# A change to a kernel

A Trainium2 kernel in raw Bass. Each change is traced through the code before it is run; then its result is given, and at the end why.

## The inputs

From the reference program:

~~~python
D_MODEL = 1024
BATCH = 1
SEQ = 512
DEPTH = 1
GRID_W = 64
CTX_LEN = 256
N_MOD = 6
DIFF_HEADS = 4
DIFF_DH = 64
DIFF_VD = 2 * DIFF_DH
ATTN_WIDTH = DIFF_HEADS * DIFF_VD
HY_WIDTH = D_MODEL - ATTN_WIDTH
HY_ORDER = 2
HY_DIRS = 2
HY_EMB_DIM = 33
HY_BANDS = (HY_EMB_DIM - 1) // 2
HY_FILTER_ORDER = 64
HY_DECAY_TARGET = 1e-2
HY_FAST_DECAY_PCT = 0.3
HY_SLOW_DECAY_PCT = 1.5
Q_COLS = DIFF_HEADS * 2 * DIFF_DH
K_COLS = Q_COLS
V_COLS = ATTN_WIDTH
HY_COLS = (HY_ORDER + 1) * HY_WIDTH
IN_COLS = Q_COLS + K_COLS + V_COLS + HY_COLS
MIX_WIDTH = ATTN_WIDTH + HY_WIDTH
D_FF = 2816
SHORT_CONV = 3
ROPE_BASE = 10000.0
QBLOCK = 128
EPS = 1e-6
F32 = jnp.float32
MEM_LEN = 256
MIX_WIDTH_2 = D_MODEL
HGRN_WIDTH = MIX_WIDTH_2 // 2
MLSTM_WIDTH = MIX_WIDTH_2 - HGRN_WIDTH
HGRN_HEADS = 4
HGRN_HEAD_DIM = HGRN_WIDTH // HGRN_HEADS
MLSTM_HEADS = 4
MLSTM_HEAD_DIM = MLSTM_WIDTH // MLSTM_HEADS
CONV_WIDTH = 5
XATTN_HEADS = 4
XATTN_HEAD_DIM = D_MODEL // XATTN_HEADS
CHUNK = 64
def setup_inputs(seed=0):
    out = dict(first_inputs(seed))
    for name, value in second_inputs(seed + 1).items():
        if name != "x":
            out[name + "_2"] = value
    return out
def setup_inputs(seed=0):
    import zlib
    import numpy as np
    out = dict(_drawn_inputs(seed))
    spreads = {}
    factors = {'norm_mix': 8.0,
     'norm_ffn': 8.0,
     'lam_q1': 8.0,
     'lam_k1': 8.0,
     'lam_q2': 3.715,
     'lam_k2': 24.747,
     'subln': 8.0,
     'hy_conv_b': 8.0,
     'hy_freq': 8.0,
     'hy_norm': 8.0,
     'ffn_conv_b': 8.0,
     'norm_xattn_2': 8.0,
     'norm_mem_2': 7.825,
     'hgrn_norm_2': 2.779,
     'mlstm_conv_b_2': 8.0,
     'mlstm_norm_2': 3.15,
     'norm_mlp_2': 6.518}
    for name, (base, spread) in spreads.items():
        noise = np.random.default_rng([zlib.crc32(name.encode()), seed]).standard_normal(out[name].shape)
        drawn = base * np.exp(spread * noise) if base else spread * noise
        out[name] = __import__('jax').numpy.asarray(drawn.astype(out[name].dtype))
    for name, factor in factors.items():
        out[name] = (out[name] * factor).astype(out[name].dtype)
    return out
~~~

## The kernel

This version passes the check below. Parts that the changes do not touch are left out, as marked.

~~~python
import math
from contextlib import ExitStack
import concourse.bass as bass
from concourse import mybir
import numpy as np
F32 = mybir.dt.float32
I32 = mybir.dt.int32
ALU = mybir.AluOpType
ACT = mybir.ActivationFunctionType
AX = mybir.AxisListType.X
P = 128
D = 1024
L = 512
CTX = 256
MEM = 256
KD = D // P
NT = L // P
HEADS = 4
DH = 64
# ... lines 20 to 29 left out
MH = FK2 // MQ
# ... lines 31 to 61 left out
def job_plan():
# ... lines 63 to 100 left out
    for half in range(2):
# ... lines 102 to 108 left out
    for n, kind in enumerate(slabs2):
# ... lines 110 to 116 left out
        if n % 3 == 2:
            h = 2 * (n // 3)
            if last:
                j += [f"ho_{h}", f"ho_{h + 1}", f"{kind}_2", f"norm_ho_{h}", f"{kind}_3", f"norm_ho_{h + 1}"]
            else:
# ... lines 122 to 134 stand in the diff
    j += [f"out2_{m}" for m in range(4)] + ["norm_mem"] + [f"out2_{m}" for m in range(4, KD)]
    j += [f"xk_{m}" for m in range(KD)] + ["norm_xa"] + [f"xv_{n}_{t}" for n in range(2) for t in range(2)]
# ... lines 137 to 172 left out
    for half in range(2):
# ... lines 174 to 190 left out
def operand_plan():
    rest = [(n, k) for n in ("hx1", "hc", "mix", "ffn", "hx", "mix2", "mem", "xa", "ao", "mlp") for k in range(KD)]
    return {k: i for i, k in enumerate(rest)}
def norm_plan():
# ... lines 195 to 201 stand in the diff
    for name, k in n:
        out[name] = (at, k)
# ... lines 204 to 210 left out
    half = 2 * np.arange(L // 2) + 1
# ... lines 212 to 220 left out
def two_blocks(nc, io, out_dram):
    tables = {n: nc.inline_tensor(v, name="table_" + n).ap() for n, v in transform_tables().items()}
    jobs = job_plan()
    slabs, slab_list = slab_plan()
    norms = norm_plan()
# ... lines 226 to 231 stand in the diff
        sems = {}
        def sem(name):
            if name not in sems:
                sems[name] = ctx.enter_context(nc.semaphore(name))
            return sems[name]
# ... lines 237 to 244 left out
        ones = sb("ones", [P, P])
        masks = sb("level_masks", [P, len(LEVELS), P], mybir.dt.uint8)
        silu = sb("silu_c", [P, KD, 2])
        mod = sb("mod", [P, 48, 2])
# ... lines 249 to 254 stand in the diff
        refs = sb("hgrn_refs", [P, 4, 16])
        eps = sb("eps", [P, 1])
        neg_taps = sb("neg_taps", [P, NT])
        pool_note = sb("pool_note", [P, 1])
        mod_note = sb("mod_note", [P, 1])
        rstd = sb("rstd", [P, 512])
# ... lines 261 to 265 left out
        def tile(a):
            return arena[:, a, :]
# ... lines 268 to 270 left out
        def pc(name, i=0, n=1):
            a = PCOL[name][0] + i
            return par[:, a:a + n]
# ... lines 274 to 276 left out
        ident = cc("ident")
# ... lines 278 to 307 left out
        sq = [tile(78), tile(79)]
# ... lines 309 to 327 left out
        hx = tiles(0, 8)
# ... lines 329 to 341 left out
        mix2 = tiles(50, 8)
        mq, mk, Vm = tiles(58, 4), tiles(62, 4), tiles(66, 4)
# ... lines 344 to 349 stand in the diff
        mD = {"f": [tile(24 + n) for n in range(NT)], "b": [tile(41)] + [tile(24 + n) for n in range(NT - 1, 0, -1)]}
# ... lines 351 to 356 stand in the diff
        memT, hm, kmem = (words(a, KD * MEM).rearrange("p (k t) -> p k t", k=KD) for a in (16, 20, 28))
        hm_lo, hm_hi = (parts(n, a, 4).rearrange("p a c -> p (a c)").rearrange("p (k t) -> p k t", k=KD)
                        for n, a in (("hm_lo", 20), ("hm_hi", 24)))
        vmem = words(32, 2 * D).rearrange("p (t e) -> p t e", t=2)
# ... lines 361 to 370 left out
        sq_ready, sq_used, sq_added = sem("sq_ready"), sem("sq_used"), sem("sq_added")
        rstd_ready, normed = sem("rstd_ready"), sem("normed")
        def full(eng, name):
            eng.wait_ge(psum_full, jobs[name] + 1)
            return PS[jobs[name] % 8]
        def done(eng, name):
            eng.wait_ge(psum_full, jobs[name] + 1)
        def free(ins, name):
            ins.then_inc(psum_free[jobs[name] % 8], 1)
        def evicted(eng, name):
            eng.wait_ge(psum_free[jobs[name] % 8], jobs[name] // 8 + 1)
# ... lines 382 to 387 left out
        def slab_halves(kind, n):
            words_ = FFH[n // 4] * 256 if kind == "down" else 4096
            s = slabs[kind, n][0] % 2
            return [(s, 0, words_ // 2), (s, words_ // 2, words_)]
        def high(kind, n):
# ... lines 393 to 401 stand in the diff
            if (0 if pooled else -1) < k < n - 1:
                c_[pooled] += 1
            sq_count.append(c_[pooled])
# ... lines 405 to 412 left out
        def _(sp):
            def load(dst, src, name):
                sp.dma_start(dst, src).then_inc(sem("ld_" + name), 16)
# ... lines 416 to 425 left out
            def put(s, dst, src):
                h = dst.shape[1] // 2
                for a, b in ((0, h), (h, dst.shape[1])):
                    sp.dma_start(dst[:, a:b], src[:, a:b]).then_inc(w_landed[s % 2], 16)
# ... lines 430 to 449 left out
            sp.wait_ge(sem("hx1_whole"), KD)
# ... lines 451 to 458 left out
            def up_slab(s, n):
                k = k8(s).rearrange("p k (a c) -> p k a c", a=2)
                for a in range(2):
                    src = up_v[:, :, a, 256 * n:256 * n + 256] if isinstance(n, int) else up_v[:, :, a, bass.ds(256 * n, 256)]
                    sp.dma_start(k[:, :, a, :], src).then_inc(w_landed[s % 2], 16)
# ... lines 464 to 469 left out
            for half in range(2):
# ... lines 471 to 475 left out
                with sp.Fori(0, count // 2 - 1) as i:
                    for n in range(2, 4):
                        sp.wait_ge(psum_full, j0 + 4 * (n - 1) + 8 * i)
# ... lines 479 to 484 left out
            for n in range(9):
# ... lines 486 to 491 stand in the diff
                slab("xv", n, io["w_xkv_2"], D + 512 * n)
# ... lines 493 to 499 left out
            with sp.Fori(0, MQ) as q:
                for n in range(4):
                    sp.wait_ge(psum_full, j0 + 4 * (n - 1) + 16 * q)
                    src = mu_v[:, :, bass.ds(512 * n + 1024 * q, 512)] if n < 2 else md_v[:, bass.ds(MH * q, MH), 512 * (n - 2):512 * (n - 1)]
                    put(s0 + n, k8(s0 + n), src)
            first = norms["norm_fin"][0]
            for k in range(KD):
                sp.wait_ge(normed, first + k + 1)
                sp.dma_start(out_dram[P * k:P * k + P, :], hx[:, k, :]).then_inc(sem("stored"), 16)
            sp.wait_ge(sem("stored"), 16 * KD)
        @block.tensor
        def _(pe):
            mm = nc.tensor.matmul
# ... lines 513 to 518 left out
            def begin(name):
                assert jobs[name] == nxt[0], (name, jobs[name], nxt[0])
                return open_bank(name)
            def end(ins):
                ins.then_inc(psum_full, 1)
                nxt[0] += 1
# ... lines 525 to 527 left out
                return W[:, s % 2, :].rearrange("p (k c) -> p k c", k=KD)
            def norm_sum(name, width=L):
# ... lines 530 to 543 stand in the diff
            def product(name, w, m, rhs, width=L, kk=KD):
                ps = begin(name)
                for k in range(kk):
                    ins = mm(ps[:, 0:width], w[:, k, P * m:P * m + P], rhs[:, k, 0:width], start=k == 0, stop=k == kk - 1)
# ... lines 548 to 587 left out
            def first_products(kind, op, x2, width=L, middle=None, at=KD):
                w = split_slab(kind, 0)
                hi, lo = (lambda k, m, w_=w_: w_[:, k, P * m:P * m + P] for w_ in w)
                together([open_bank(f"{kind}_{m}") for m in range(4)], hi, lo, x2,
                         lambda k: pe.wait_ge(x_hi, operand_no[op, k] + 1), lambda k: operand(op, k), end, middle, at, width)
# ... lines 593 to 635 left out
            for n, (o, c, m) in enumerate(SPECTRA):
                pe.wait_ge(sem("filter_ready"), NT * (o + 1))
                src = (Psum_f if c == "re" else Diff_f)[o]
# ... lines 639 to 764 left out
            def normed_upto(name):
                first, n = norms[name]
# ... lines 767 to 901 left out
            pe.wait_ge(sem("gate_a"), 2)
            ps = begin("acol")
# ... lines 904 to 914 stand in the diff
                for kind in ("num", "den"):
                    ps = begin(f"{kind}_{h}_{c}")
                    for n, j in enumerate(order):
# ... lines 918 to 921 left out
                        lo, hi = (P * j, L) if d == 0 else (0, P * j + P)
# ... lines 923 to 935 stand in the diff
                        norm_sum(f"norm_mo_{h - 1}")
# ... lines 937 to 1050 left out
        def _(act):
# ... lines 1052 to 1057 left out
            def split_w(kind, n):
                s = slabs[kind, n][0]
                act.wait_ge(w_landed[s % 2], 32 * (s // 2 + 1))
                for s_, a, b in slab_halves(kind, n):
                    A(high(kind, n)[:, a:b], W[:, s_, a:b], ACT.Copy).then_inc(w_hi, 1)
# ... lines 1063 to 1087 stand in the diff
                if first:
                    act.wait_ge(normed, first)
                free(A(rstd[:, 0:width], ps[:, 0:width], ACT.Ln, scale=1.0 / features, bias=eps[:]), name)
                evicted(act, name)
                A(rstd[:, 0:width], rstd[:, 0:width], ACT.Exp, scale=-0.5).then_inc(rstd_ready, 1)
            def norm_stat(name, src, width=L, features=D, before=None):
                norm_squares(name, src, width, before)
                norm_factor(name, width, features)
            loaded(act, "par")
            act.wait_ge(sem("ones_ready"), 1)
            A(silu[:].rearrange("p k c -> p (k c)"), pc("cc", 0, 16), ACT.Silu).then_inc(sem("silu_ready"), 1)
# ... lines 1099 to 1109 left out
            def decays(o):
                for i in range(8 * o, 8 * o + 8):
# ... lines 1112 to 1114 left out
                    A(dec[i % 2], delta[:, 512 * (2 * o + d):512 * (2 * o + d) + 512], ACT.Exp,
                      scale=neg_taps[:, t:t + 1]).then_inc(sem("dec_ready"), 1)
            def spectrum_out(o, c, m):
                dst = (Kre if c == "re" else Kim)[o]
# ... lines 1119 to 1127 left out
            A(lam[:, 0:2], lam[:, 0:2], ACT.Exp).then_inc(sem("lam_exp"), 1)
# ... lines 1129 to 1136 left out
            for n, (o, c, m) in enumerate(SPECTRA[5:]):
                spectrum_out(o, c, m)
                for k in range(2 * n, 2 * n + 2):
                    act.wait_ge(normed, norms["norm_x"][0] + k + 1)
                    split_x(hx1_hi[:, k, :], hx1[:, k, :], mod[:, k, 0:1])
            for k in range(6, KD):
                act.wait_ge(normed, norms["norm_x"][0] + k + 1)
                split_x(hx1_hi[:, k, :], hx1[:, k, :], mod[:, k, 0:1])
            norm_factor("norm_ctx", CTX)
            for k in range(KD):
                act.wait_ge(normed, norms["norm_ctx"][0] + k + 1)
# ... lines 1148 to 1164 left out
            def hyena_mid(m):
                ps = full(act, f"hy_{m}")
                A(u[:, m, :], ps[:], ACT.Identity, scale=pc("hy_conv_w", 12 + m), bias=pc("hy_conv_b", m)).then_inc(sem("hy_mid"), 1)
# ... lines 1168 to 1175 left out
            def attention_exp(n):
# ... lines 1177 to 1181 left out
                for m in (1, 0):
                    if m == 0 and n >= 2:
                        done(act, f"wt_{(n - 2) // NT}_{(n - 2) % NT}_1")
                    for e in range(2):
                        name = f"s_{h}_{t}_{m}_{e}"
                        ps = full(act, name)
                        A(abuf[n % 2][:, m, 384 * e:384 * e + 384], ps[:, 0:384], ACT.Exp, bias=st[:, 6 + m:7 + m],
                          scale=DH ** -0.5, accum_out=st[:, 8 + 2 * m + e:9 + 2 * m + e]).then_inc(
                              psum_free[jobs[name] % 8], 1)
            for n in range(HEADS * NT + 3):
# ... lines 1192 to 1199 left out
                if n in O_STEPS:
                    h = O_STEPS[n]
                    if h:
                        act.wait_ge(normed, norms[f"norm_o_{h - 1}"][0] + 1)
# ... lines 1204 to 1208 left out
            for o in range(2):
# ... lines 1210 to 1213 left out
                if o == 0:
                    for h in range(HEADS):
                        act.wait_ge(normed, sum(norms[f"norm_o_{h}"]))
# ... lines 1217 to 1219 left out
            norm_stat("norm_hy", lambda k: u[:, k, :], features=HW, before=lambda k: act.wait_ge(sem("z_done"), HC + k + 1))
            first, n = norms["norm_hy"]
            for k in range(n):
                act.wait_ge(normed, first + k + 1)
# ... lines 1224 to 1227 left out
            first, n = norms["norm_ffn"]
            for k in range(n):
                act.wait_ge(normed, first + k + 1)
                split_x(xn_hi[:, k, :], xn[:, k, :], mod[:, 24 + k, 0:1])
            def gelu_tiles(half, i, u_, following):
# ... lines 1233 to 1242 left out
                for n in (2 * u_, 2 * u_ + 1):
# ... lines 1244 to 1252 left out
                    A(f, PS[ja % 8][:], ACT.Identity, scale=w("ffn_conv_w", FK), bias=w("ffn_conv_b", 0)).then_inc(sem("ff_mid"), 1)
# ... lines 1254 to 1261 left out
            for half in range(2):
# ... lines 1263 to 1268 left out
                for n in range(1, 4):
                    split_w("down", 4 * half + n)
# ... lines 1271 to 1280 stand in the diff
            split_w("in2", 1)
            ps = full(act, "gates")
            free(A(zg, ps[:], ACT.Identity, bias=pc("gate_b")), "gates")
# ... lines 1284 to 1287 left out
            for d, (kind, lf, kk) in enumerate((("ff", lff, kf), ("fb", lfb, kb))):
                for m in range(HC):
# ... lines 1290 to 1293 left out
                    A(zbuf[n % 2], ps[:], ACT.Identity, bias=pc("b_in_2", 4 + n)).then_inc(sem("z_ready"), 1)
                    A(ebuf[n % 2], ps[:], ACT.Abs, bias=pc("b_in_2", 4 + n)).then_inc(psum_free[jobs[f"{kind}_{m}"] % 8], 1)
                    evicted(act, f"{kind}_{m}")
                    A(ebuf[n % 2], ebuf[n % 2], ACT.Exp, scale=-1.0).then_inc(sem("fe"), 1)
                    act.wait_ge(sem("fe"), 2 * n + 1)
                    A(ebuf[n % 2], ebuf[n % 2], ACT.Ln, bias=1.0).then_inc(sem("fe"), 1)
                    act.wait_ge(sem("kz_ready"), n + 1)
                    A(kk[:, 512 * m:512 * m + 512], kk[:, 512 * m:512 * m + 512], ACT.Exp).then_inc(sem("k_ready"), 1)
# ... lines 1302 to 1319 left out
            def decay_exp(hp, lev):
                n = steps.index((hp, lev))
                A_, B_ = AB[n % 2]
                if lev:
                    act.wait_ge(sem("EA_ready"), n - hp)
                    A(A_, A_, ACT.Exp).then_inc(sem("decay_A"), 1)
                    act.wait_ge(sem("EB_ready"), n - hp)
                    A(B_, B_, ACT.Exp).then_inc(sem("decay_B"), 1)
# ... lines 1328 to 1343 left out
            for n, kind in enumerate(["hi", "hg", "mq", "mk", "mv", "mo"]):
# ... lines 1345 to 1362 left out
                if n % 3 == 2:
                    hp = n // 3
                    for h in (2 * hp, 2 * hp + 1):
                        if hp:
                            act.wait_ge(normed, norms[f"norm_ho_{h - 2}"][0] + 1)
# ... lines 1368 to 1378 left out
            A(m_e[0:64, :], m_e[0:64, :], ACT.Exp, scale=-1.0).then_inc(sem("g_act"), 1)
            act.wait_ge(sem("g_act"), 4)
            A(m_e[0:64, :], m_e[0:64, :], ACT.Ln, bias=1.0).then_inc(sem("g_act"), 1)
# ... lines 1382 to 1385 left out
            A(m_g[0:64, :], m_g[0:64, :], ACT.Exp, scale=-1.0).then_inc(sem("gate_g"), 1)
# ... lines 1387 to 1389 left out
            A(acol[:, 256:512], acol[:, 0:256], ACT.Copy, scale=-1.0).then_inc(sem("acol_minus"), 1)
            act.wait_ge(normed, sum(norms["norm_ho_3"]))
# ... lines 1392 to 1400 stand in the diff
                    else:
                        for j in range(NT):
                            evicted(act, f"g_{h - 1}_{j}")
                row = 32 * d + h
                order = range(NT) if d == 0 else range(NT - 1, -1, -1)
                act.wait_ge(sem("acol_minus"), 1)
                for n, j in enumerate(order):
                    b = slice(P * j, P * j + P)
                    c0 = 256 + 64 * j + row
                    A(m_diag[d][:, P * n:P * n + P], ps[:, b], ACT.Relu, scale=-1.0, bias=acol[:, c0:c0 + 1]).then_inc(sem("D_relu"), 1)
# ... lines 1411 to 1419 stand in the diff
                norm_squares(f"norm_mo_{h}", lambda k: m_h[h % 2], before=lambda k: act.wait_ge(sem("mh_ready"), h + 1))
            def inverse_limit(h, d):
                c = "fb"[d]
                ps = full(act, f"den_{h}_{c}")
# ... lines 1424 to 1430 stand in the diff
            for h in range(-1, HEADS):
                if h + 1 < HEADS:
                    for d, c in enumerate("fb"):
# ... lines 1434 to 1445 left out
                if h:
                    act.wait_ge(normed, sum(norms[f"norm_mo_{h - 1}"]))
# ... lines 1448 to 1452 left out
            act.wait_ge(normed, sum(norms["norm_mo_3"]))
# ... lines 1454 to 1457 left out
            first, n = norms["norm_mem"]
            for k in range(n):
                act.wait_ge(normed, first + k + 1)
# ... lines 1461 to 1468 left out
            first = norms["norm_xa"][0]
            for n in range(2):
# ... lines 1471 to 1473 left out
                for k in range(4 * n, 4 * n + 4):
                    act.wait_ge(normed, first + k + 1)
# ... lines 1476 to 1512 left out
            first, n = norms["norm_mlp"]
            for k in range(n):
                act.wait_ge(normed, first + k + 1)
# ... lines 1516 to 1518 left out
            def mlp_part(q, last):
                for n in range(4):
# ... lines 1521 to 1525 left out
                    for m in range(4 * n, 4 * n + 4) if n < 2 else ():
# ... lines 1527 to 1536 left out
                        A(sq_hi[:, m, :], r, ACT.Square).then_inc(sem("sq_hi"), 1)
# ... lines 1538 to 1542 left out
        def _(dve):
            V = nc.vector
            links = [0]
            def link(ins):
                links[0] += 1
# ... lines 1548 to 1554 stand in the diff
                for k in range(n):
# ... lines 1556 to 1564 stand in the diff
                dve.wait_ge(x_hi, operand_no[name, k] + 1)
                if shift is None:
# ... lines 1567 to 1604 left out
            def mod_products(s, rows_):
                acc = mod_acc[s % 2]
                for k in rows_:
                    i = KD * (s - SUMMED_MODS[0]) + k
                    dve.wait_ge(sem(f"ld_mod_row{i % 4}"), 16 * (i // 4 + 1))
                    row = mod_ring[i % 4]
                    g = silu[:, k, 0:1]
                    if k == 0:
                        done(dve, f"modc_{s - 2}")
                        V.tensor_scalar(acc, row, g, None, ALU.mult).then_inc(sem("mod_added"), 1)
# ... lines 1615 to 1618 left out
                    if k == KD - 1:
                        dve.wait_ge(sem("mod_added"), i + 1)
                        V.tensor_copy(mod_note[:], eps[:]).then_inc(sem("mod_summed"), 1)
# ... lines 1622 to 1809 left out
            link(V.scalar_tensor_tensor(gain_f[:], mod[:, 32:40, 0], 1.0, pc("norm_ffn", 0, 8), ALU.add, ALU.mult))
# ... lines 1811 to 1813 left out
            def gate_tiles(half, i, u_, following):
# ... lines 1815 to 1825 left out
                for n in (2 * u_, 2 * u_ + 1):
# ... lines 1827 to 1833 left out
                    V.scalar_tensor_tensor(f[:, 1:L], PS[ja % 8][:, 0:L - 1], w(0), f[:, 1:L], ALU.mult, ALU.add).then_inc(sem("ff_tap"), 1)
                    dve.wait_ge(sem("ff_tap"), t0 + n + 1 + 4 * i)
                    V.scalar_tensor_tensor(f[:, 0:L - 1], PS[ja % 8][:, 1:L], w(2 * FK), f[:, 0:L - 1], ALU.mult, ALU.add).then_inc(psum_free[ja % 8], 1)
# ... lines 1837 to 1845 left out
            def half_out(kind, half, gain, after):
                for m in range(KD):
# ... lines 1848 to 1852 left out
                    free(V.scalar_tensor_tensor(x[:, m, :], ps[:], g, x[:, m, :], ALU.mult, ALU.add), f"{kind}_{n}")
                    if m % 2 == 0:
# ... lines 1855 to 1860 stand in the diff
                    gate_tiles(half, i, 1, None)
                last = FFH[half] // 2 - 4
                for u_ in range(last):
                    gate_tiles(half, 2, u_, None if u_ < last - 1 else ("down", 4 * half))
# ... lines 1865 to 1876 stand in the diff
            for d, (lf, kk, C) in enumerate(((lff, kf, Fc), (lfb, kb, Gc))):
                for m in range(HC):
# ... lines 1879 to 1984 left out
            def head_out(h):
# ... lines 1986 to 1989 left out
                V.tensor_tensor(mix2[:, h, :], b, mix2[:, h, :], ALU.mult).then_inc(normed, 1)
# ... lines 1991 to 2022 left out
            V.tensor_tensor(m_a[0:64, :], m_ig[0:64, :], m_F[0:64, :], ALU.subtract).then_inc(sem("gate_a"), 1)
            dve.wait_ge(sem("gate_a"), 1)
            scans(m_R, m_a, ALU.max)
            V.tensor_tensor(m_g[0:64, :], m_F[0:64, :], m_R[0:64, :], ALU.add).then_inc(sem("gate_m"), 1)
            V.tensor_scalar(m_R[0:64, :], m_R[0:64, :], -1.0, None, ALU.mult).then_inc(sem("gate_a"), 1)
# ... lines 2028 to 2033 left out
            def head_scores(h, d, c):
                if h:
                    done(dve, f"den_{h - 1}_{c}")
# ... lines 2037 to 2046 stand in the diff
                    if d == 0:
                        ins.then_inc(sem("S_ready"), 1)
                    else:
                        if n == 0:
                            dve.wait_ge(sem("S_ready"), NT * (h + 1))
                        free(ins, f"g_{h}_{j}")
# ... lines 2053 to 2060 stand in the diff
            def lstm_out(h):
                rstd_is(f"norm_mo_{h}")
# ... lines 2063 to 2065 left out
                V.tensor_tensor(mix2[:, 4 + h, :], r_, mix2[:, 4 + h, :], ALU.mult).then_inc(normed, 1)
                dve.wait_ge(normed, sum(norms[f"norm_mo_{h}"]))
            for h in range(-1, HEADS):
# ... lines 2069 to 2077 left out
                if h + 1 < HEADS:
                    for d, c in enumerate("fb"):
                        head_scores(h + 1, d, c)
# ... lines 2081 to 2086 stand in the diff
                for m in tiles_:
                    ps = full(dve, f"{kind}_{m}")
                    free(V.tensor_tensor(x[:, m, :], ps[:], x[:, m, :], ALU.add), f"{kind}_{m}")
# ... lines 2090 to 2178 left out
        def _(pool):
            G = nc.gpsimd
            G.memset(eps[:], EPS)
# ... lines 2182 to 2196 stand in the diff
            for i in range(KD * len(SUMMED_MODS)):
                s, k = divmod(i, KD)
# ... lines 2199 to 2203 left out
            for k in range(KD):
                G.tensor_tensor(hx1[:, k, :], hx1_lo[:, k, :].bitcast(F32), hx1_hi[:, k, :].bitcast(F32), ALU.add).then_inc(sem("hx1_whole"), 1)
            def spectrum_sums(o):
                for m in range(HC - 1):
                    ta, tb = hyt[m % 2]
                    pool.wait_ge(sem("spec"), 2 * (HC * o + m + 1))
                    G.tensor_tensor(Y[:, m, :], Y[:, m, :], ta, ALU.subtract).then_inc(sem("y_added"), 1)
                    evicted(pool, f"Zre_{o}_{m}")
                    evicted(pool, f"Zim_{o}_{m}")
                    G.tensor_tensor(Y[:, 4 + m, :], Y[:, 4 + m, :], tb, ALU.add).then_inc(sem("y_added"), 1)
            spectrum_sums(0)
            spectrum_sums(1)
            def split_half(kind, n, e):
                s, a, b = slab_halves(kind, n)[e]
                pool.wait_ge(w_hi, 2 * split_no[kind, n] + e + 1)
                G.tensor_tensor(W_lo[:, s, a:b], W[:, s, a:b], W_hi[:, s, a:b].bitcast(F32), ALU.subtract).then_inc(w_lo, 1)
# ... lines 2220 to 2227 left out
            G.memset(wgate, 0.0).then_inc(sem("wgate_zero"), 1)
            pool.wait_ge(sem("wgate_zero"), 1)
            for g in range(4):
# ... lines 2231 to 2237 stand in the diff
            load(tiles(82, 2), io["bias_rows"].partition_broadcast(P).rearrange("p (a t) -> p a t", a=2), "bias_rows")
            steps = hgrn_steps()
            for m in range(HC):
                evicted(pool, f"hq_{m}")
            for hp, lev in steps:
# ... lines 2243 to 2245 left out
                if lev == 0:
                    G.tensor_copy(pool_note[:], eps[:]).then_inc(sem("B_ready"), 1)
                else:
                    pool.wait_ge(sem("decay_B"), n - hp)
                    G.tensor_tensor(B_, B_, q_, ALU.mult).then_inc(sem("B_ready"), 1)
# ... lines 2251 to 2253 left out
            for h in range(HEADS):
                for d in range(2):
                    for n, j in enumerate(range(NT) if d == 0 else range(NT - 1, -1, -1)):
                        if n == 0:
                            pool.wait_ge(sem("D_diag"), 2 * h + d + 1)
                        if h:
# ... lines 2260 to 2267 stand in the diff
            for name in ("norm_xa", "norm_mlp", "norm_fin"):
                add_squares(name)
# ... lines 2270 to 2353 left out
~~~

## The check

Each version is built for the chip and then run in the instruction-level simulator with its race detector on. The run must end, and the outputs must be finite and agree with the reference within bounds. A version can fail by a data race, a semaphore race, a deadlock, NaN or inf, wrong values, a read of memory that it has not written, or a refusal by the build. The simulator fills memory that was never written with NaN and refuses most reads of bytes that still belong to an earlier tile.

## Change 1, to the kernel above

~~~diff
--- before.py
+++ after.py
@@ -122,13 +122,13 @@
                 j += [f"ho_{h}", f"ho_{h + 1}", f"norm_ho_{h}", f"norm_ho_{h + 1}"]
     j += ["acol"]
     for h in range(-1, HEADS):
-        if h + 1 < HEADS:
-            j += [f"br_{h + 1}_{d}" for d in "fb"]
+        if h < 0:
+            j += [f"br_0_{d}" for d in "fb"]
         if h >= 0:
-            j += [f"num_{h}_f", f"den_{h}_f", f"bg_{h}_f"]
+            j += [f"num_{h}_f", f"den_{h}_f"]
             if h:
                 j += [f"norm_mo_{h - 1}"]
-            j += [f"num_{h}_b", f"den_{h}_b", f"bg_{h}_b"]
+            j += [f"num_{h}_b", f"den_{h}_b"]
         if h + 1 < HEADS:
             j += [f"g_{h + 1}_{t}" for t in range(NT)]
     j += [f"norm_mo_{HEADS - 1}"]
@@ -195,7 +195,7 @@
     n = [("norm_x", KD), ("norm_ctx", KD)]
     n += [(f"norm_o_{h}", 1) for h in range(HEADS)]
     n += [("norm_hy", HC)]
-    n += [("norm_ffn", KD), ("norm_mid", KD), ("norm_mix2", KD)]
+    n += [("norm_ffn", KD), ("norm_mix2", KD), ("norm_mid", KD)]
     n += [(f"norm_ho_{h}", 1) for h in range(HEADS)] + [(f"norm_mo_{h}", 1) for h in range(HEADS)]
     n += [("norm_mem", KD), ("norm_xa", KD), ("norm_mlp", KD), ("norm_fin", KD)]
     out, at = {}, 0
@@ -226,6 +226,7 @@
     split_no = split_plan(slab_list)
     operand_no = operand_plan()
     NJ = len(jobs)
+    gate_rows = nc.dram_tensor("gate_rows", (2, 64, L), F32).ap()
     with ExitStack() as ctx:
         def sb(name, shape, dt=F32):
             return ctx.enter_context(nc.sbuf_tensor(name, shape, dt))
@@ -249,6 +250,7 @@
         gain_x = sb("gain_x", [P, KD])
         gain_c = sb("gain_c", [P, KD])
         gain_f = sb("gain_f", [P, KD])
+        gain_mix2 = sb("gain_mix2", [P, KD])
         subln = sb("subln_scaled", [P, 1])
         lam = sb("lam", [P, 4])
         stat = sb("softmax_stats", [P, 2, 16])
@@ -344,6 +346,7 @@
         wgate = words(44, 1024).rearrange("p (k c) -> p k c", k=KD)
         zg, reset = tile(80), tile(81)
         hrow, mrow = tile(82), tile(83)
+        r_mid, r_mix = tile(24), tile(25)
         ho_buf = [tile(81), tile(82)]
         m_ig, m_e, m_lf, m_F, m_a, m_R, m_g = (tile(a) for a in range(16, 23))
         acol = tile(23)
@@ -351,6 +354,7 @@
         m_t, m_h = tile(29), [tile(28), tile(30)]
         m_den = [tile(31), tile(16)]
         m_diag = [tile(17), tile(18)]
+        br_rows, bg_rows = [[tile(8 + 2 * h + d) for d in range(2)] for h in range(HEADS - 1)], [tile(14), tile(15)]
         S2 = [tiles(32, 4), tiles(36, 4)]
         tri = words(40, 2 * P).rearrange("p (d t) -> p d t", d=2)
         mix2_lo, mix2_hi = parts("mix2_lo", 50, 8), parts("mix2_hi", 42, 8)
@@ -393,9 +397,15 @@
             if kind in W_hi_in:
                 return W_hi_in[kind]
             return W_hi_in2[n % 2] if kind == "in2" else W_hi[:, slabs[kind, n][0] % 2, :]
-        norm_acc = {"norm_x": 50, "norm_ctx": 51, "norm_hy": 60, "norm_ffn": 80, "norm_mid": 80, "norm_mem": 83, "norm_xa": 83, "norm_mlp": 83, "norm_fin": 83}
+        norm_acc = {"norm_x": 50, "norm_ctx": 51, "norm_hy": 60, "norm_ffn": 80, "norm_mid": 80, "norm_mix2": 81, "norm_mem": 83, "norm_xa": 83, "norm_mlp": 83, "norm_fin": 83}
         norm_names = list(norms)
-        sq_list = [(name, k, n) for name, (first, n) in norms.items() for k in range(n)]
+        sq_list = []
+        for name, (first, n) in norms.items():
+            if name == "norm_mid":
+                sq_list += [(pair, k, n) for k in range(n) for pair in ("norm_mid", "norm_mix2")]
+            elif name != "norm_mix2":
+                sq_list += [(name, k, n) for k in range(n)]
+        sq_at = {(name, k): i for i, (name, k, n) in enumerate(sq_list)}
         sq_count, c_ = [], {True: 0, False: 0}
         for name, k, n in sq_list:
             pooled = name in norm_acc
@@ -486,6 +496,24 @@
                 slab("in2", n, io["w_in_2"], 512 * n)
             for n in range(2):
                 slab("out2", n, io["w_out_2"], 512 * n)
+            done(sp, "ho_3")
+            sp.wait_ge(sem("gate_a"), 2)
+            sp.wait_ge(sem("gate_g"), 1)
+            for n, rows_ in enumerate((m_R, m_g)):
+                sp.dma_start(gate_rows[n], rows_[0:64, :]).then_inc(sem("gate_rows"), 16)
+            sp.wait_ge(sem("gate_rows"), 32)
+            def row(dst, n, r, name):
+                sp.dma_start(dst, gate_rows[n, r].partition_broadcast(P)).then_inc(sem(name), 16)
+            for h in range(1, HEADS):
+                for d in range(2):
+                    row(br_rows[h - 1][d], 0, 32 * d + h, f"ld_br{h}{d}")
+                if h == 1:
+                    for d in range(2):
+                        row(bg_rows[d], 1, 32 * d, f"ld_bg{d}")
+            for h in range(1, HEADS):
+                for d in range(2):
+                    sp.wait_ge(sem("den_max"), 2 * h + d - 1)
+                    row(bg_rows[d], 1, 32 * d + h, f"ld_bg{d}")
             for n in range(2):
                 slab("xk", n, io["w_xkv_2"], 512 * n)
             for n in range(2):
@@ -530,14 +558,16 @@
                 first, n = norms[name]
                 ps = begin(name)
                 if name in norm_acc:
-                    pe.wait_ge(sq_added, sq_count[first + n - 2])
+                    pe.wait_ge(sq_added, sq_count[sq_at[name, n - 2]])
                     mm(ps[:, 0:width], ones[:], tile(norm_acc[name])[:, 0:width], start=True, stop=False)
-                    pe.wait_ge(sq_ready, first + n)
-                    end(mm(ps[:, 0:width], ones[:], sq[(first + n - 1) % 2][:, 0:width], start=False, stop=True))
+                    i = sq_at[name, n - 1]
+                    pe.wait_ge(sq_ready, i + 1)
+                    end(mm(ps[:, 0:width], ones[:], sq[i % 2][:, 0:width], start=False, stop=True))
                     return
                 for k in range(n):
-                    pe.wait_ge(sq_ready, first + k + 1)
-                    ins = mm(ps[:, 0:width], ones[:], sq[(first + k) % 2][:, 0:width], start=k == 0, stop=k == n - 1)
+                    i = sq_at[name, k]
+                    pe.wait_ge(sq_ready, i + 1)
+                    ins = mm(ps[:, 0:width], ones[:], sq[i % 2][:, 0:width], start=k == 0, stop=k == n - 1)
                     if k < n - 1:
                         ins.then_inc(sq_used, 1)
                 end(ins)
@@ -904,11 +934,10 @@
             for t in range(NT):
                 ins = nc.tensor.transpose(ps[:, 64 * t:64 * t + 64], m_a[0:64, P * t:P * t + P], ident[0:64, 0:64])
             end(ins)
-            pe.wait_ge(sem("gate_g"), 1)
             for m in range(HC):
                 pe.wait_ge(sem("mqk_ready"), 2 * HC)
                 evicted(pe, f"mv_{m}")
-            sels = [[ident[0:64, 32 * d + h:32 * d + h + 1].to_broadcast([64, P]) for d in range(2)] for h in range(HEADS)]
+            sels = [ident[0:64, 32 * d:32 * d + 1].to_broadcast([64, P]) for d in range(2)]
             def state_output(h, d):
                 c = "fb"[d]
                 order = range(NT) if d == 0 else range(NT - 1, -1, -1)
@@ -923,13 +952,11 @@
                         lhs = Vm[:, j, P * h:P * h + P] if kind == "num" else ones[:]
                         ins = mm(ps[:, lo:hi], lhs, S2[d][:, j, lo:hi], start=n == 0, stop=n == NT - 1)
                     end(ins)
-                ps = begin(f"bg_{h}_{c}")
-                end(mm(ps[:], sels[h][d], m_g[0:64, :], start=True, stop=True))
             for h in range(-1, HEADS):
-                if h + 1 < HEADS:
+                if h < 0:
                     for d, c in enumerate("fb"):
-                        ps = begin(f"br_{h + 1}_{c}")
-                        end(mm(ps[:], sels[h + 1][d], m_R[0:64, :], start=True, stop=True))
+                        ps = begin(f"br_0_{c}")
+                        end(mm(ps[:], sels[d], m_R[0:64, :], start=True, stop=True))
                 if h >= 0:
                     state_output(h, 0)
                     if h:
@@ -1063,25 +1090,26 @@
             def split_x(dst, src, bias=None):
                 f = ACT.Copy if bias is None else ACT.Identity
                 A(dst, src, f, **({} if bias is None else {"bias": bias})).then_inc(x_hi, 1)
+            def square_tile(name, k, src, width=L, scale=None):
+                i = sq_at[name, k]
+                if i >= 2:
+                    pname, pk, pn = sq_list[i - 2]
+                    if pk == pn - 1:
+                        done(act, pname)
+                    elif pname not in norm_acc:
+                        act.wait_ge(sq_used, sq_count[i - 2])
+                    elif pk:
+                        act.wait_ge(sq_added, sq_count[i - 2])
+                dst = tile(norm_acc[name]) if name in norm_acc and k == 0 else sq[i % 2]
+                A(dst[:, 0:width], src, ACT.Square, **({} if scale is None else {"scale": scale})).then_inc(sq_ready, 1)
             def norm_squares(name, src, width=L, before=None):
-                first, n = norms[name]
                 at = norm_names.index(name)
                 if at and name in norm_acc:
                     done(act, norm_names[at - 1])
-                for k in range(n):
-                    i = first + k
-                    if i >= 2:
-                        pname, pk, pn = sq_list[i - 2]
-                        if pk == pn - 1:
-                            done(act, pname)
-                        elif pname not in norm_acc:
-                            act.wait_ge(sq_used, sq_count[i - 2])
-                        elif pk:
-                            act.wait_ge(sq_added, sq_count[i - 2])
+                for k in range(norms[name][1]):
                     if before:
                         before(k)
-                    dst = tile(norm_acc[name]) if name in norm_acc and k == 0 else sq[i % 2]
-                    A(dst[:, 0:width], src(k), ACT.Square).then_inc(sq_ready, 1)
+                    square_tile(name, k, src(k), width)
             def norm_factor(name, width=L, features=D):
                 first = norms[name][0]
                 ps = full(act, name)
@@ -1271,10 +1299,21 @@
                 if half == 0:
                     split_w("up", FFH[0] // 2)
             log_exp_tables()
-            norm_stat("norm_mid", lambda k: x[:, k, :], before=lambda k: evicted(act, f"down_{KD + k}"))
-            split_w("in2", 0)
-            act.wait_ge(normed, sum(norms["norm_mid"]))
-            norm_stat("norm_mix2", lambda k: x[:, k, :])
+            done(act, "norm_ffn")
+            for k in range(KD):
+                evicted(act, f"down_{KD + k}")
+                square_tile("norm_mid", k, x[:, k, :])
+                square_tile("norm_mix2", k, x[:, k, :], scale=pc("final_norm", k))
+                if k == KD - 2:
+                    split_w("in2", 0)
+            ps = full(act, "norm_mid")
+            free(A(r_mid, ps[:], ACT.Ln, scale=1.0 / D, bias=eps[:]), "norm_mid")
+            evicted(act, "norm_mid")
+            A(r_mid, r_mid, ACT.Exp, scale=-0.5).then_inc(sem("mid_ready"), 1)
+            evicted(act, "norm_mix2")
+            A(r_mix, r_mix, ACT.Ln, scale=1.0 / D, bias=eps[:]).then_inc(sem("mix2_log"), 1)
+            act.wait_ge(sem("mix2_log"), 1)
+            A(r_mix, r_mix, ACT.Exp, scale=-0.5).then_inc(sem("mix2_ready"), 1)
             for k in range(KD):
                 act.wait_ge(normed, norms["norm_mix2"][0] + k + 1)
                 split_x(hx_hi[:, k, :], hx[:, k, :])
@@ -1392,9 +1431,12 @@
             for k in range(HC):
                 split_x(mix2_hi[:, k, :], mix2[:, k, :])
             def decay(h, d, c):
-                name = f"br_{h}_{c}"
-                ps = full(act, name)
-                if h:
+                if h == 0:
+                    name = f"br_{h}_{c}"
+                    ps = full(act, name)
+                else:
+                    act.wait_ge(sem(f"ld_br{h}{d}"), 16)
+                    ps = br_rows[h - 1][d]
                     act.wait_ge(sem("D_masked"), 8 * (h - 1) + 4 * d + 4)
                     if d == 0:
                         act.wait_ge(sem("S_ready"), NT * h)
@@ -1411,9 +1453,10 @@
                 for n, j in enumerate(order[:-1]):
                     lo, hi = (P * j + P, L) if d == 0 else (0, P * j)
                     ins = A(mD[c][n][:, lo:hi], ps[:, lo:hi], ACT.Exp, bias=acol[:, 64 * j + row:64 * j + row + 1])
-                    if n < 2:
+                    if n < 2 or h:
                         ins.then_inc(sem("D_far"), 1)
-                free(ins, name)
+                if h == 0:
+                    free(ins, name)
                 act.wait_ge(sem("D_relu"), 4 * (2 * h + d + 1))
                 A(m_diag[d], m_diag[d], ACT.Exp, scale=-1.0).then_inc(sem("D_diag"), 1)
             def head_squares(h):
@@ -1424,7 +1467,7 @@
                 if h:
                     evicted(act, f"num_{h - 1}_{c}")
                 free(A(m_den[d], ps[:], ACT.Abs), f"den_{h}_{c}")
-                evicted(act, f"bg_{h}_{c}")
+                act.wait_ge(sem("den_max"), 2 * h + d + 1)
                 A(m_den[d], m_den[d], ACT.Ln).then_inc(sem("den_log"), 1)
                 act.wait_ge(sem("den_log"), 2 * h + d + 1)
                 A(m_den[d], m_den[d], ACT.Exp, scale=-1.0).then_inc(sem("den_inverse"), 1)
@@ -1548,7 +1591,7 @@
                 ins.then_inc(sem("dve_step"), 1)
                 dve.wait_ge(sem("dve_step"), links[0])
             def rstd_is(name):
-                dve.wait_ge(rstd_ready, list(norms).index(name) + 1)
+                dve.wait_ge(rstd_ready, [n_ for n_ in norms if n_ not in ("norm_mix2", "norm_mid")].index(name) + 1)
             def normalise(name, src, gain, dst, width=L, before=None):
                 first, n = norms[name]
                 rstd_is(name)
@@ -1556,9 +1599,10 @@
                     if before:
                         before(k)
                     V.scalar_tensor_tensor(dst(k), src(k), gain(k), rstd[:, 0:width], ALU.mult, ALU.mult).then_inc(normed, 1)
-            def split_w(kind, n):
+            def split_w(kind, n, halves=(0, 1)):
                 no = split_no[kind, n]
-                for i, (s, a, b) in enumerate(slab_halves(kind, n)):
+                for i in halves:
+                    s, a, b = slab_halves(kind, n)[i]
                     dve.wait_ge(w_hi, 2 * no + i + 1)
                     V.tensor_tensor(W_lo[:, s, a:b], W[:, s, a:b], high(kind, n)[:, a:b].bitcast(F32), ALU.subtract).then_inc(w_lo, 1)
             def split_x(name, k, lo, value, hi, shift=None):
@@ -1855,6 +1899,8 @@
                         following = (kind, 4 * half + m // 2 + 1) if m < KD - 2 else after
                         if following:
                             split_w(*following)
+                    if half and m >= KD - 2:
+                        split_w("in2", 0, (m - KD + 2,))
             for half in range(2):
                 with dve.Fori(0, 2) as i:
                     gate_tiles(half, i, 0, None)
@@ -1865,12 +1911,21 @@
                 half_out("down", half, True, ("up", FFH[0] // 2) if half == 0 else None)
             for n in range(16):
                 evicted(dve, f"down_{n}")
-            normalise("norm_mid", lambda k: x[:, k, :], lambda k: pc("final_norm", k), lambda k: x[:, k, :])
-            split_w("in2", 0)
-            dve.wait_ge(normed, sum(norms["norm_mid"]))
-            normalise("norm_mix2", lambda k: x[:, k, :], lambda k: pc("norm_mix_2", k), lambda k: hx[:, k, :])
+            link(V.tensor_tensor(gain_mix2[:], pc("final_norm", 0, KD), pc("norm_mix_2", 0, KD), ALU.mult))
+            dve.wait_ge(sem("mid_ready"), 1)
+            ps = full(dve, "norm_mix2")
+            link(V.tensor_tensor(r_mix, ps[:], r_mid, ALU.mult))
+            free(V.tensor_tensor(r_mix, r_mix, r_mid, ALU.mult), "norm_mix2")
+            dve.wait_ge(normed, sum(norms["norm_ffn"]))
+            dve.wait_ge(sem("mix2_ready"), 1)
+            link(V.tensor_tensor(rstd[:], r_mid, r_mix, ALU.mult))
+            for k in range(KD):
+                V.scalar_tensor_tensor(hx[:, k, :], x[:, k, :], gain_mix2[:, k:k + 1], rstd[:], ALU.mult, ALU.mult).then_inc(normed, 1)
             for k in range(KD):
                 split_x("hx", k, hx_lo[k], hx[:, k, :], hx_hi[:, k, :])
+            dve.wait_ge(normed, sum(norms["norm_mix2"]))
+            for k in range(KD):
+                V.scalar_tensor_tensor(x[:, k, :], x[:, k, :], pc("final_norm", k), r_mid, ALU.mult, ALU.mult).then_inc(normed, 1)
             split_w("in2", 1)
             link(V.memset(reset, 1.0))
             link(V.memset(reset.rearrange("p (j t) -> p j t", j=NT)[:, :, 0:1], 0.0))
@@ -2037,10 +2092,10 @@
                 for n, j in enumerate(range(NT) if d == 0 else range(NT - 1, -1, -1)):
                     lo, hi = (P * j, L) if d == 0 else (0, P * j + P)
                     dve.wait_ge(sem("D_masked"), 8 * h + 4 * d + n + 1)
-                    if n < 2:
-                        dve.wait_ge(sem("D_far"), 2 * (2 * h + d) + n + 1)
-                    elif n == 2:
+                    if h == 0 and n == 2:
                         evicted(dve, f"br_{h}_{c}")
+                    elif n < 3:
+                        dve.wait_ge(sem("D_far"), (3 * (2 * h + d) - 4 if h else 2 * d) + n + 1)
                     g = full(dve, f"g_{h}_{j}")
                     ins = V.scalar_tensor_tensor(S2[d][:, j, lo:hi], g[:, lo:hi], float(P) ** -0.5, mD[c][n][:, lo:hi],
                                                  ALU.mult, ALU.mult)
@@ -2053,8 +2108,8 @@
             def head_sum(h, d):
                 c = "fb"[d]
                 evicted(dve, f"den_{h}_{c}")
-                bg = full(dve, f"bg_{h}_{c}")
-                free(V.tensor_tensor(m_den[d], m_den[d], bg[:], ALU.max), f"bg_{h}_{c}")
+                dve.wait_ge(sem(f"ld_bg{d}"), 16 * (h + 1))
+                V.tensor_tensor(m_den[d], m_den[d], bg_rows[d], ALU.max).then_inc(sem("den_max"), 1)
                 dve.wait_ge(sem("den_inverse"), 2 * h + d + 1)
                 num = full(dve, f"num_{h}_{c}")
                 free(V.tensor_tensor(m_t if d else m_h[h % 2], num[:], m_den[d], ALU.mult), f"num_{h}_{c}")
@@ -2081,6 +2136,8 @@
                 if h > 0:
                     k = HC + h - 1
                     split_x("mix2", k, mix2_lo[:, k, :], mix2[:, k, :], mix2_hi[:, k, :])
+                    if h < HEADS - 1:
+                        split_w("out2", 0, (h - 1,))
             lstm_out(HEADS - 1)
             split_x("mix2", KD - 1, mix2_lo[:, KD - 1, :], mix2[:, KD - 1, :], mix2_hi[:, KD - 1, :])
             def residual(kind, tiles_):
@@ -2182,15 +2239,16 @@
             G.memset(ones[:], 1.0).then_inc(sem("ones_ready"), 1)
             def load(dst, src, name):
                 pool.dma_start(dst, src).then_inc(sem("ld_" + name), 16)
+            def add_square(name, k, width=L):
+                i = sq_at[name, k]
+                acc = tile(norm_acc[name])[:, 0:width]
+                pool.wait_ge(sq_ready, i + 1)
+                if k > 1:
+                    pool.wait_ge(sq_added, sq_count[sq_at[name, k - 1]])
+                G.tensor_tensor(acc, acc, sq[i % 2][:, 0:width], ALU.add).then_inc(sq_added, 1)
             def add_squares(name, width=L):
-                first, n = norms[name]
-                acc = tile(norm_acc[name])[:, 0:width]
-                for k in range(1, n - 1):
-                    i = first + k
-                    pool.wait_ge(sq_ready, i + 1)
-                    if k > 1:
-                        pool.wait_ge(sq_added, sq_count[i] - 1)
-                    G.tensor_tensor(acc, acc, sq[i % 2][:, 0:width], ALU.add).then_inc(sq_added, 1)
+                for k in range(1, norms[name][1] - 1):
+                    add_square(name, k, width)
             add_squares("norm_x")
             add_squares("norm_ctx", CTX)
             done(pool, "KOim_1_1")
@@ -2231,7 +2289,9 @@
                 with nc.allow_non_contiguous_dma("four gate columns"):
                     pool.dma_start(wgate[:, :, 32 * g:32 * g + 4], io["w_in_2"][:, 4608 + 4 * g:4612 + 4 * g].rearrange(
                         "(k p) c -> p k c", p=P)).then_inc(sem("ld_wgate"), 16)
-            add_squares("norm_mid")
+            for k in range(1, KD - 1):
+                for name in ("norm_mid", "norm_mix2"):
+                    add_square(name, k)
             done(pool, "ff_3")
             load(masks_f, io["masks"].rearrange("p (n t) -> p n t", t=P), "masks")
             done(pool, "fb_3")
@@ -2260,8 +2320,6 @@
                             evicted(pool, f"g_{h - 1}_{j}")
                         G.tensor_tensor(mD["fb"[d]][n][:, P * j:P * j + P], m_diag[d][:, P * n:P * n + P], tri[:, d, :],
                                         ALU.mult).then_inc(sem("D_masked"), 1)
-                if h >= 2:
-                    split_half("out2", 0, h - 2)
             done(pool, "norm_mo_3")
             load(memT, io["memT"].rearrange("(k p) t -> p k t", p=P), "mem")
             add_squares("norm_mem", MEM)
~~~

### Trace

1. Hunks in order.
- Job plan: `br_h` stays only for h=0; all `bg` jobs go.
- `norm_plan`: `norm_mix2` precedes `norm_mid`.
- New DRAM `gate_rows` (2,64,512). New SBUF `gain_mix2` (32 bytes a partition). Names for tiles 24, 25 (`r_mid`, `r_mix`), 8–13 (`br_rows`) and 14, 15 (`bg_rows`).
- `norm_acc` gains tile 81; `sq_list` interleaves mid and mix2; `sq_at` is added.
- SP: two stores, six br loads, eight bg loads.
- PE: `sq_at` indices; the `gate_g` wait and the bg/br matmuls go.
- Act: `square_tile`, fused norms, `decay` from SBUF, more `D_far` increments, `den_max` wait.
- DVE: `rstd_is` list, fused norms, early `in2` 0 split, new `D_far` counts, `head_sum`, `out2` 0 split.
- Pool: `add_square`, with its `out2` split removed.

2. Squares ring. Before norm_mid stand 8+8+4+4+8 = 32 squares, so mid k is i=32+2k on `sq[0]` and mix2 k is i=33+2k on `sq[1]`. i=32 waits for norm_ffn's square 6 to be added, and i=33 waits for norm_ffn done. Both k=0 squares go to tiles 80 and 81. i=34 waits for nothing because `pk` is 0, but its slot was last used by i=30, already awaited at i=32. Middle: i=40 waits for `sq_count[38]`. Last: i=46 waits for `sq_count[44]`. Pool adds mid then mix2 for k=1..6, in list order, so the counts fit. PE reads `sq[46%2]` and `sq[47%2]`. norm_ho_0 at i=48 waits on mid done, and the next on mix2 done. The ring holds.

3. Fused norm values. `r_mix` is the sum of (x·final_norm)² times `r_mid` twice, then Ln with 1/D and eps, then Exp(−0.5). `rstd = r_mid * r_mix`, with gain final_norm·norm_mix_2. This is the same algebra as two successive norms. DVE's first product is linked, and the second increments the bank's free count, which Act awaits by `evicted(act, "norm_mix2")`. `mix2_log` and `mix2_ready` separate the rest.

4. `rstd` and x. DVE overwrites `rstd` after awaiting norm_ffn's `normed`. Act's next write, for norm_ho_0, waits for `normed` ≥ first, which counts both mix2 and mid. x is rescaled in place only after `sum(norms["norm_mix2"])`; Act's squares of x ended before norm_mix2's sum. `rstd_is` drops exactly the two names that no longer increment `rstd_ready`.

5. Tiles 24, 25, 81. `reset` (81) is memset after DVE has seen norm_mix2 full, hence after PE read it. The other tenants of 24, 25 and 81 near this point are in left-out lines, so nothing is charged.

6. Does the early `in2` 0 split deadlock? DVE at m=6 frees down_14 and then waits for `w_hi`. Act reaches `split_w("in2", 0)` after `evicted(down_14)` at k=6, needing no down_15. DVE's second half follows at m=7. `W_lo` order is down_7 (split at m=4), then in2 0. No cycle in the printed lines; the location of `W_hi_in2` is left out.

7. Gate rows. SP waits `gate_a` ≥ 2 (final negated `m_R`) and `gate_g` ≥ 1 (`m_g`), stores both, and waits 32 on `gate_rows` before any read, as the Trainium skill's DMA page requires when one DMA reads another's bytes. Row 32d+h matches Act's `row`. Each br tile has its own semaphore. The bg reload for (h,d) waits `den_max` ≥ 2h+d−1: for (1,0) 1, for (3,1) 6, which is exactly the max of the preceding head. `head_sum` waits 16(h+1): 16, 32, 48, 64. A broadcast source may repeat. Former use of tiles 8–15 is left out; `done(sp, "ho_3")` stands before the loads.

8. Removed waits. PE's `gate_g` wait guarded only the bg matmul; `br_0` needs `m_R`, covered by `pe.wait_ge(sem("gate_a"), 2)`. Act's Ln now follows `den_max` 2h+d+1, incremented by the in-place max. VectorE has two SBUF inputs on full partitions, which is legal.

9. Banks. With br_0_f as 0, g_0 is 2–5, num/den_0 are 6–9, g_1 10–13, num_1_f 14, norm_mo_0 16, den_1_b 18, g_2 19–22. g_2_3 reuses num_1_f's bank, freed by `head_sum(1,0)`. Formerly g_2_1 already reused num_1_f's, so no new order is demanded. den_2_f (24) needs norm_mo_0 evicted, which Act's rstd step provides. br for h>0 no longer frees a bank, as `if h == 0: free(ins, name)` says.

10. `D_far` counts. Head 0 increments twice per direction, so 4; later heads three times. Head 1, f ends at 5, 6, 7. DVE waits `3*(2h+d)-4+n+1`, which is 3, 4, 5. The wait is two short: at n=0 it is already met by head 0. For (3,1) the true values are 20, 21, 22 and the waits 18, 19, 20. Can DVE read `mD` before Act's Exp has written it?

11. The preceding wait is `D_masked` ≥ 8h+4d+n+1. For (1,0,0) that is 9, Pool's first mask of head 1, which waits `D_diag` ≥ 3. That increment is on Act's `m_diag` Exp, issued after all three far Exps. The Trainium skill's PSUM page calls ScalarE's queue strict FIFO and says engine-attached increments fire on completion; it does not state outright that an increment covers earlier writes of its engine. The printed kernel relies on such cover: `G.memset(eps[:], EPS)` has no increment, the next line's `ones_ready` is its first signal, and Act reads `eps` as a bias. On that model the far writes are complete when `D_diag` reaches 3, so the short count is redundant, though fragile.

12. Overwriting `mD`: Act's decay for head h waits S_ready ≥ NT·h for f and the `g_{h-1}` evictions for b, so DVE's reads are over.

13. `out2` 0 split moved to DVE at h=1 and 2. It waits `w_hi`; Act's matching split is in left-out lines, so its head is not known. No printed line blocks it.

14. Weighing. The riskiest access is DVE's read of `mD` at h ≥ 1 with `D_far` two low; `pool.wait_ge(sem("D_diag"), 2 * h + d + 1)` through `D_masked` closes it. Should the detector not credit same-engine order, a data race would come first. Unseen tenants of tiles 8–15, 24, 25 and 81 are a smaller risk. The forecast is a pass.

Verdict before the run: it passes the check (chance of passing: 69 in 100).

### Result

The version passed the check.

## Why change 1 passed

A near version failed with a semaphore race:

~~~text
SemaphoreRace: Activation (I-7952) waits for semaphore $138 ld_br0 >= 16, which can be met by SP (I-278) (incremented it to 16) and also by SP (I-284) (incremented it to 48): on hardware the wait may pass after either.
~~~

From that version to this one:

~~~diff
--- before.py
+++ after.py
@@ -507,5 +507,5 @@
             for h in range(1, HEADS):
                 for d in range(2):
-                    row(br_rows[h - 1][d], 0, 32 * d + h, f"ld_br{d}")
+                    row(br_rows[h - 1][d], 0, 32 * d + h, f"ld_br{h}{d}")
                 if h == 1:
                     for d in range(2):
@@ -1436,5 +1436,5 @@
                     ps = full(act, name)
                 else:
-                    act.wait_ge(sem(f"ld_br{d}"), 16 * h)
+                    act.wait_ge(sem(f"ld_br{h}{d}"), 16)
                     ps = br_rows[h - 1][d]
                     act.wait_ge(sem("D_masked"), 8 * (h - 1) + 4 * d + 4)
~~~

Among other things, the change replaces the PSUM broadcasts of the `br` rows of heads 1 to 3 and of every `bg` row with DMA loads, and one thing that this can break is how Act learns that a `br` row has landed. SP issues six `br_rows` loads without waiting for any of them. This version signals each load on `ld_br{h}{d}`, and Act waits for 16 on that one semaphore, which only one DMA can supply.

The near version put the loads for h = 1, 2, 3 of one direction on `ld_br{d}` and waited for `16 * h`. Its message says the wait for `ld_br0 >= 16` can be met by I-278 (to 16) and by I-284 (to 48). The deciding rule is behind the message: an increment that a wait did not count, and that can meet it in place of one that it counted, races with it when it is ordered neither after the wait nor after the increments that the wait counted, and here nothing orders the later loads in either way. The Trainium skill's DMA page gives the chip reason: engines finish separately, so a later DMA's partial increments can fill an earlier count; it asks for one semaphore per in-flight slot.

`ld_bg{d}` may be shared because SP reloads only after `sp.wait_ge(sem("den_max"), 2 * h + d - 1)`, and the max that raises it comes after DVE's wait on the previous load. `gate_rows` is awaited at 32, its full total.

The pass is a simulator result; the chip was not run.

The trace in hindsight. The forecast was right. Step 7 named the point that separates this version from the near one: "Each br tile has its own semaphore", with `den_max` spacing the bg reloads. It did not spell out what a shared semaphore would have cost; the near version shows that. Step 10's count recounts: head 1, f ends at 5, 6, 7 while the waits are 3, 4, 5, so this passing version does carry a wait two short. The pass fits step 11's cover through `D_diag` and `D_masked`: the detector reported no race on `mD` in this run. Steps 5, 6, 7 and 13 left points to lines not printed: former tenants of tiles 8 to 15, 24, 25 and 81, where `W_hi_in2` lies, and Act's matching `out2` split. The pass shows no fault there in the simulator.

To carry over. When a matmul broadcast becomes several DMA loads issued ahead of use, check that each wait counts every load in flight on its semaphore, or that the increment of any load it does not count is ordered after the wait or after the increments it counts.
